# VectorE synchronisation around the low-part splits of the first SSM output weight pairs

A Trainium2 kernel in raw Bass, reviewed for correctness before it was run.

## The reference

~~~python
import math
import jax, jax.numpy as jnp
from jax import lax
import numpy as np
D_MODEL = 1024
BATCH = 1
SEQ = 512
DEPTH = 2
N_MIXERS = 2
SSM_GROUP = 16
SSM_GROUPS = D_MODEL // SSM_GROUP
SSM_STATE = 64
CONV_WIDTH = 3
FFN_HIDDEN = ((8 * D_MODEL + 3 * 256 - 1) // (3 * 256)) * 256
N_SSM_LAYERS = (DEPTH + 1) // 2
N_CONV_LAYERS = DEPTH // 2
RMS_EPS = 1e-6
DT_MIN = 1e-3
DT_MAX = 1e-1
def rms_norm(x, g):
    x32 = x.astype(jnp.float32)
    y = x32 * lax.rsqrt(jnp.mean(x32 * x32, axis=-1, keepdims=True) + RMS_EPS)
    return (y * g.astype(jnp.float32)).astype(x.dtype)
def modulate(h, shift, scale):
    return h * (1.0 + scale) + shift
def _ssm_combine(e1, e2):
    a1r, a1i, b1r, b1i = e1
    a2r, a2i, b2r, b2i = e2
    ar = a2r * a1r - a2i * a1i
    ai = a2r * a1i + a2i * a1r
    br = a2r * b1r - a2i * b1i + b2r
    bi = a2r * b1i + a2i * b1r + b2i
    return (ar, ai, br, bi)
def s5_mixer(h, a_re, a_im, log_step, b_re, b_im, c_re, c_im, d, w_out):
    bsz, seqlen, _ = h.shape
    f32 = jnp.float32
    u = h.astype(f32).reshape(bsz, seqlen, SSM_GROUPS, SSM_GROUP)
    lr = jnp.minimum(a_re.astype(f32), -1e-4)
    li = a_im.astype(f32)
    dt = jnp.exp(log_step.astype(f32))[:, None]
    mag = jnp.exp(lr * dt)
    abr = mag * jnp.cos(li * dt)
    abi = mag * jnp.sin(li * dt)
    den = lr * lr + li * li
    qr = ((abr - 1.0) * lr + abi * li) / den
    qi = (abi * lr - (abr - 1.0) * li) / den
    br, bim = b_re.astype(f32), b_im.astype(f32)
    bbar_re = qr[..., None] * br - qi[..., None] * bim
    bbar_im = qr[..., None] * bim + qi[..., None] * br
    bu_re = jnp.einsum('blgh,gph->blgp', u, bbar_re)
    bu_im = jnp.einsum('blgh,gph->blgp', u, bbar_im)
    a_r = jnp.broadcast_to(abr[None, None], (1, seqlen, SSM_GROUPS, SSM_STATE))
    a_i = jnp.broadcast_to(abi[None, None], (1, seqlen, SSM_GROUPS, SSM_STATE))
    _, _, xr, xi = lax.associative_scan(_ssm_combine, (a_r, a_i, bu_re, bu_im), axis=1)
    y = (jnp.einsum('ghp,blgp->blgh', c_re.astype(f32), xr)
         - jnp.einsum('ghp,blgp->blgh', c_im.astype(f32), xi))
    y = y.reshape(bsz, seqlen, D_MODEL) + d.astype(f32) * h.astype(f32)
    y = jax.nn.gelu(y).astype(h.dtype)
    val, gate = jnp.split(y @ w_out, 2, axis=-1)
    return val * jax.nn.sigmoid(gate)
def short_conv_mixer(h, w_in, conv_w, w_out):
    bg, cg, v = jnp.split(h @ w_in, 3, axis=-1)
    cv = cg * v
    conv = lax.conv_general_dilated(
        cv, conv_w[:, None, :].astype(cv.dtype), window_strides=(1,),
        padding=[(CONV_WIDTH - 1, 0)], dimension_numbers=('NWC', 'WIO', 'NWC'),
        feature_group_count=D_MODEL)
    return (bg * conv) @ w_out
def swiglu(h, w_in, w_out):
    g, u = jnp.split(h @ w_in, 2, axis=-1)
    return (jax.nn.silu(g) * u) @ w_out
def first_inputs(seed: int = 0) -> dict:
    key = jax.random.key(seed)
    ks = jax.random.split(key, 24)
    D, G, P, H, F = D_MODEL, SSM_GROUPS, SSM_STATE, SSM_GROUP, FFN_HIDDEN
    nrm = jax.random.normal
    x = nrm(ks[0], (BATCH, SEQ, D), jnp.float32)
    c = nrm(ks[1], (BATCH, D), jnp.float32)
    norm1_g = 1.0 + 0.02 * nrm(ks[2], (DEPTH, D), jnp.float32)
    norm2_g = 1.0 + 0.02 * nrm(ks[3], (DEPTH, D), jnp.float32)
    w_ada = 0.5 * D ** -0.5 * nrm(ks[4], (DEPTH, D, 6 * D), jnp.float32)
    b_ada = 0.01 * nrm(ks[5], (DEPTH, 6 * D), jnp.float32)
    n_idx = jnp.arange(P, dtype=jnp.float32)
    ssm_a_re = -0.5 + 0.01 * nrm(ks[6], (N_SSM_LAYERS, G, P), jnp.float32)
    ssm_a_im = math.pi * n_idx + 0.01 * nrm(ks[7], (N_SSM_LAYERS, G, P), jnp.float32)
    ssm_log_step = jax.random.uniform(ks[8], (N_SSM_LAYERS, G), jnp.float32,
                                      math.log(DT_MIN), math.log(DT_MAX))
    ssm_b_re = (2 * H) ** -0.5 * nrm(ks[9], (N_SSM_LAYERS, G, P, H), jnp.float32)
    ssm_b_im = (2 * H) ** -0.5 * nrm(ks[10], (N_SSM_LAYERS, G, P, H), jnp.float32)
    ssm_c_re = (2 * P) ** -0.5 * nrm(ks[11], (N_SSM_LAYERS, G, H, P), jnp.float32)
    ssm_c_im = (2 * P) ** -0.5 * nrm(ks[12], (N_SSM_LAYERS, G, H, P), jnp.float32)
    ssm_d = nrm(ks[13], (N_SSM_LAYERS, D), jnp.float32)
    ssm_w_out = D ** -0.5 * nrm(ks[14], (N_SSM_LAYERS, D, 2 * D), jnp.float32)
    conv_w_in = D ** -0.5 * nrm(ks[15], (N_CONV_LAYERS, D, 3 * D), jnp.float32)
    conv_w = CONV_WIDTH ** -0.5 * nrm(ks[16], (N_CONV_LAYERS, CONV_WIDTH, D), jnp.float32)
    conv_w_out = D ** -0.5 * nrm(ks[17], (N_CONV_LAYERS, D, D), jnp.float32)
    w_ffn_in = D ** -0.5 * nrm(ks[18], (DEPTH, D, 2 * F), jnp.float32)
    w_ffn_out = F ** -0.5 * nrm(ks[19], (DEPTH, F, D), jnp.float32)
    final_g = 1.0 + 0.02 * nrm(ks[20], (D,), jnp.float32)
    return {"x": x, "c": c, "norm1_g": norm1_g, "norm2_g": norm2_g,
            "w_ada": w_ada, "b_ada": b_ada,
            "ssm_a_re": ssm_a_re, "ssm_a_im": ssm_a_im, "ssm_log_step": ssm_log_step,
            "ssm_b_re": ssm_b_re, "ssm_b_im": ssm_b_im,
            "ssm_c_re": ssm_c_re, "ssm_c_im": ssm_c_im,
            "ssm_d": ssm_d, "ssm_w_out": ssm_w_out,
            "conv_w_in": conv_w_in, "conv_w": conv_w, "conv_w_out": conv_w_out,
            "w_ffn_in": w_ffn_in, "w_ffn_out": w_ffn_out, "final_g": final_g}
def first_block(x, c, norm1_g, norm2_g, w_ada, b_ada,
              ssm_a_re, ssm_a_im, ssm_log_step, ssm_b_re, ssm_b_im,
              ssm_c_re, ssm_c_im, ssm_d, ssm_w_out,
              conv_w_in, conv_w, conv_w_out,
              w_ffn_in, w_ffn_out, final_g):
    c_act = jax.nn.silu(c)
    for i in range(DEPTH):
        mods = c_act @ w_ada[i] + b_ada[i]
        sh1, sc1, g1, sh2, sc2, g2 = [m[:, None, :] for m in jnp.split(mods, 6, axis=-1)]
        h = modulate(rms_norm(x, norm1_g[i]), sh1, sc1)
        j = i // N_MIXERS
        if i % N_MIXERS == 0:
            mix = s5_mixer(h, ssm_a_re[j], ssm_a_im[j], ssm_log_step[j],
                           ssm_b_re[j], ssm_b_im[j], ssm_c_re[j], ssm_c_im[j],
                           ssm_d[j], ssm_w_out[j])
        else:
            mix = short_conv_mixer(h, conv_w_in[j], conv_w[j], conv_w_out[j])
        x = x + g1 * mix
        h = modulate(rms_norm(x, norm2_g[i]), sh2, sc2)
        x = x + g2 * swiglu(h, w_ffn_in[i], w_ffn_out[i])
    return rms_norm(x, final_g)
N_ATTN_LAYERS = (DEPTH + 1) // 2
N_HGRN_LAYERS = DEPTH // 2
ATTN_HEAD_DIM = 64
ATTN_HEADS = D_MODEL // ATTN_HEAD_DIM
DILATED_PATTERNS = ((128, 1), (512, 4), (2048, 16))
N_GROUPS = len(DILATED_PATTERNS)
ROPE_THETA = 10000.0
HGRN_EXPAND = 128
HGRN_HEADS = D_MODEL // HGRN_EXPAND
HGRN_DK = HGRN_EXPAND
HGRN_DV = D_MODEL // HGRN_HEADS
HGRN_CHUNK = 64
D_FF = 4 * D_MODEL
LN_EPS = 1e-5
DEEPNORM_ALPHA = (2 * DEPTH) ** 0.25
DEEPNORM_BETA = (8 * DEPTH) ** -0.25
F32 = jnp.float32
def layer_norm(x, g, b):
    xf = x.astype(F32)
    mu = jnp.mean(xf, axis=-1, keepdims=True)
    var = jnp.mean(jnp.square(xf - mu), axis=-1, keepdims=True)
    return ((xf - mu) * lax.rsqrt(var + LN_EPS) * g.astype(F32) + b.astype(F32)).astype(x.dtype)
def rotary(x, pos):
    e = x.shape[-1]
    half = e // 2
    inv = ROPE_THETA ** (-jnp.arange(half, dtype=F32) * (2.0 / e))
    ang = pos.astype(F32)[:, None] * inv[None, :]
    cos = jnp.cos(ang)[None, :, None, :]
    sin = jnp.sin(ang)[None, :, None, :]
    xf = x.astype(F32)
    x1, x2 = xf[..., :half], xf[..., half:]
    return jnp.concatenate([x1 * cos - x2 * sin, x2 * cos + x1 * sin], axis=-1).astype(x.dtype)
def dilated_window_attention(q, k, v, window, dilation):
    B, S, H, E = q.shape
    blk = window // dilation
    span = dilation * blk
    s_pad = -(-S // span) * span
    n = s_pad // dilation
    nb = n // blk
    pad = ((0, 0), (0, s_pad - S), (0, 0), (0, 0))
    def to_blocks(t):
        t = jnp.pad(t, pad).reshape(B, n, dilation, H, E).transpose(0, 2, 1, 3, 4)
        return t.reshape(B * dilation, nb, blk, H, E)
    def with_prev(t):
        prev = jnp.pad(t, ((0, 0), (1, 0), (0, 0), (0, 0), (0, 0)))[:, :-1]
        return jnp.concatenate([prev, t], axis=2)
    qb, kb, vb = to_blocks(q), to_blocks(k), to_blocks(v)
    kk, vv = with_prev(kb), with_prev(vb)
    s = jnp.einsum('znqhe,znkhe->znhqk', qb, kk).astype(F32) * (E ** -0.5)
    qi = jnp.arange(blk)[:, None]
    kj = jnp.arange(2 * blk)[None, :]
    dist = qi + blk - kj
    in_band = (dist >= 0) & (dist <= blk)
    kabs = jnp.arange(nb)[:, None, None] * blk + kj[None] - blk
    valid = in_band[None] & (kabs >= 0)
    s = jnp.where(valid[None, :, None], s, -jnp.inf)
    m = jnp.max(s, axis=-1, keepdims=True)
    p = jnp.exp(s - m)
    l = jnp.sum(p, axis=-1, keepdims=True)
    o = jnp.einsum('znhqk,znkhe->znqhe', (p / l).astype(v.dtype), vv)
    lse = (m + jnp.log(l))[..., 0].transpose(0, 1, 3, 2)
    def from_blocks(t):
        t = t.reshape(B, dilation, n, *t.shape[3:]).swapaxes(1, 2)
        return t.reshape(B, s_pad, *t.shape[3:])[:, :S]
    return from_blocks(o), from_blocks(lse)
def dilated_attention_mixer(x, w_in, w_out):
    B, S, _ = x.shape
    proj = (x @ w_in).reshape(B, S, N_GROUPS, 3, ATTN_HEADS, ATTN_HEAD_DIM)
    pos = jnp.arange(S)
    outs, lses = [], []
    for g, (window, dilation) in enumerate(DILATED_PATTERNS):
        q = rotary(proj[:, :, g, 0], pos)
        k = rotary(proj[:, :, g, 1], pos)
        o, lse = dilated_window_attention(q, k, proj[:, :, g, 2], window, dilation)
        outs.append(o)
        lses.append(lse)
    wts = jax.nn.softmax(jnp.stack(lses, axis=0), axis=0)
    o = jnp.einsum('gbsh,gbshe->bshe', wts, jnp.stack(outs, axis=0).astype(F32))
    return o.reshape(B, S, ATTN_HEADS * ATTN_HEAD_DIM).astype(x.dtype) @ w_out
def forget_lower_bounds(lb_logits):
    c = jnp.cumsum(jax.nn.softmax(lb_logits.astype(F32), axis=0), axis=0)
    return c - c[0]
def hgrn2_mixer(x, w_in, w_out, norm_g, lb):
    B, S, _ = x.shape
    H, K, V, C = HGRN_HEADS, HGRN_DK, HGRN_DV, HGRN_CHUNK
    nc = S // C
    q_raw, f_raw, i_raw = jnp.split(x @ w_in, [H * K, 2 * H * K], axis=-1)
    z = f_raw.astype(F32)
    log_f = jnp.logaddexp(jnp.log(lb), jnp.log1p(-lb) + jax.nn.log_sigmoid(z))
    key = (1.0 - lb) * jax.nn.sigmoid(-z)
    q = jax.nn.silu(q_raw.astype(F32))
    v = i_raw.astype(F32)
    def chunks(t, d):
        return t.reshape(B, nc, C, H, d).transpose(0, 3, 1, 2, 4)
    q, key, log_f, v = chunks(q, K), chunks(key, K), chunks(log_f, K), chunks(v, V)
    b = jnp.cumsum(log_f, axis=3)
    q_dec = q * jnp.exp(b)
    k_dec = key * jnp.exp(-b)
    causal = jnp.tril(jnp.ones((C, C), dtype=bool))
    a = jnp.where(causal, jnp.einsum('bhcid,bhcjd->bhcij', q_dec, k_dec), 0.0)
    o_intra = jnp.einsum('bhcij,bhcje->bhcie', a, v)
    b_last = b[:, :, :, -1:, :]
    kv = jnp.einsum('bhcjd,bhcje->bhcde', key * jnp.exp(b_last - b), v)
    chunk_decay = jnp.exp(b_last[:, :, :, 0, :])
    def step(state, inp):
        dec, kv_c = inp
        return dec[..., None] * state + kv_c, state
    s0 = jnp.zeros((B, H, K, V), F32)
    _, states = lax.scan(step, s0, (jnp.moveaxis(chunk_decay, 2, 0), jnp.moveaxis(kv, 2, 0)))
    o_inter = jnp.einsum('bhcid,cbhde->bhcie', q_dec, states)
    o = (o_intra + o_inter).transpose(0, 2, 3, 1, 4).reshape(B, S, H, V)
    o = o * lax.rsqrt(jnp.mean(o * o, axis=-1, keepdims=True) + RMS_EPS) * norm_g.astype(F32).reshape(H, V)
    return o.reshape(B, S, H * V).astype(x.dtype) @ w_out
def squared_relu_mlp(x, w_up, w_down):
    return jnp.square(jax.nn.relu(x @ w_up)) @ w_down
def second_inputs(seed: int = 0) -> dict:
    key = jax.random.key(seed)
    ks = jax.random.split(key, 13)
    d_attn_in = N_GROUPS * 3 * ATTN_HEADS * ATTN_HEAD_DIM
    d_attn_out = ATTN_HEADS * ATTN_HEAD_DIM
    d_hgrn_in = 2 * HGRN_HEADS * HGRN_DK + HGRN_HEADS * HGRN_DV
    d_hgrn_out = HGRN_HEADS * HGRN_DV
    nrm = lambda k, shape, scale: jax.random.normal(k, shape, F32) * scale
    return {
        'x': nrm(ks[0], (BATCH, SEQ, D_MODEL), 1.0),
        'attn_w_in': nrm(ks[1], (N_ATTN_LAYERS, D_MODEL, d_attn_in), D_MODEL ** -0.5),
        'attn_w_out': nrm(ks[2], (N_ATTN_LAYERS, d_attn_out, D_MODEL), d_attn_out ** -0.5 * DEEPNORM_BETA),
        'hgrn_w_in': nrm(ks[3], (N_HGRN_LAYERS, D_MODEL, d_hgrn_in), D_MODEL ** -0.5),
        'hgrn_w_out': nrm(ks[4], (N_HGRN_LAYERS, d_hgrn_out, D_MODEL), d_hgrn_out ** -0.5 * DEEPNORM_BETA),
        'hgrn_norm_g': 1.0 + nrm(ks[5], (N_HGRN_LAYERS, d_hgrn_out), 0.02),
        'lb_logits': nrm(ks[6], (DEPTH, HGRN_HEADS * HGRN_DK), 0.1),
        'ln_mix_g': 1.0 + nrm(ks[7], (DEPTH, D_MODEL), 0.02),
        'ln_mix_b': nrm(ks[8], (DEPTH, D_MODEL), 0.02),
        'ln_ffn_g': 1.0 + nrm(ks[9], (DEPTH, D_MODEL), 0.02),
        'ln_ffn_b': nrm(ks[10], (DEPTH, D_MODEL), 0.02),
        'ffn_w_up': nrm(ks[11], (DEPTH, D_MODEL, D_FF), D_MODEL ** -0.5),
        'ffn_w_down': nrm(ks[12], (DEPTH, D_FF, D_MODEL), D_FF ** -0.5 * DEEPNORM_BETA),
    }
def second_block(x, attn_w_in, attn_w_out, hgrn_w_in, hgrn_w_out, hgrn_norm_g, lb_logits,
              ln_mix_g, ln_mix_b, ln_ffn_g, ln_ffn_b, ffn_w_up, ffn_w_down):
    lbs = forget_lower_bounds(lb_logits)
    for i in range(DEPTH):
        j = i // N_MIXERS
        if i % N_MIXERS == 0:
            y = dilated_attention_mixer(x, attn_w_in[j], attn_w_out[j])
        else:
            y = hgrn2_mixer(x, hgrn_w_in[j], hgrn_w_out[j], hgrn_norm_g[j], lbs[i])
        x = layer_norm(DEEPNORM_ALPHA * x + y, ln_mix_g[i], ln_mix_b[i])
        y = squared_relu_mlp(x, ffn_w_up[i], ffn_w_down[i])
        x = layer_norm(DEEPNORM_ALPHA * x + y, ln_ffn_g[i], ln_ffn_b[i])
    return x
def setup_inputs(seed=0):
    out = dict(first_inputs(seed))
    for name, value in second_inputs(seed + 1).items():
        if name != "x":
            out[name + "_2"] = value
    return out
def reference(
    x, c, norm1_g, norm2_g, w_ada, b_ada, ssm_a_re, ssm_a_im, ssm_log_step, ssm_b_re, ssm_b_im,
    ssm_c_re, ssm_c_im, ssm_d, ssm_w_out, conv_w_in, conv_w, conv_w_out, w_ffn_in, w_ffn_out,
    final_g, attn_w_in_2, attn_w_out_2, hgrn_w_in_2, hgrn_w_out_2, hgrn_norm_g_2, lb_logits_2,
    ln_mix_g_2, ln_mix_b_2, ln_ffn_g_2, ln_ffn_b_2, ffn_w_up_2, ffn_w_down_2,
):
    x = first_block(
        x, c, norm1_g, norm2_g, w_ada, b_ada, ssm_a_re, ssm_a_im, ssm_log_step, ssm_b_re,
        ssm_b_im, ssm_c_re, ssm_c_im, ssm_d, ssm_w_out, conv_w_in, conv_w, conv_w_out, w_ffn_in,
        w_ffn_out, final_g,
    )
    return second_block(
        x, attn_w_in_2, attn_w_out_2, hgrn_w_in_2, hgrn_w_out_2, hgrn_norm_g_2, lb_logits_2,
        ln_mix_g_2, ln_mix_b_2, ln_ffn_g_2, ln_ffn_b_2, ffn_w_up_2, ffn_w_down_2,
    )
_drawn_inputs = setup_inputs
def setup_inputs(seed=0):
    import zlib
    import numpy as np
    out = dict(_drawn_inputs(seed))
    spreads = {}
    factors = {'norm1_g': 4.498,
     'norm2_g': 6.319,
     'b_ada': 2.91,
     'ssm_a_re': 64.0,
     'ssm_a_im': 47.384,
     'ssm_log_step': 55.64,
     'ssm_b_re': 64.0,
     'ssm_b_im': 64.0,
     'ssm_c_re': 64.0,
     'ssm_c_im': 64.0,
     'final_g': 2.819,
     'hgrn_norm_g_2': 24.077,
     'lb_logits_2': 8.0}
    for name, (base, spread) in spreads.items():
        noise = np.random.default_rng([zlib.crc32(name.encode()), seed]).standard_normal(out[name].shape)
        drawn = base * np.exp(spread * noise) if base else spread * noise
        out[name] = __import__('jax').numpy.asarray(drawn.astype(out[name].dtype))
    for name, factor in factors.items():
        out[name] = (out[name] * factor).astype(out[name].dtype)
    return out
~~~

## The kernel before

This version passed the check below.

Parts that the change does not touch are left out, as marked.

~~~python
import itertools
import math
from contextlib import ExitStack
import numpy as np
from concourse import mybir
from concourse.alu_op_type import AluOpType as ALU
F32 = mybir.dt.float32
F32R = mybir.dt.float32r
BF16 = mybir.dt.bfloat16
I32 = mybir.dt.int32
ACT = mybir.ActivationFunctionType
AX = mybir.AxisListType
P = 128
D = 1024
T = 512
KT = D // P
HALF = 4 * 512
FFN0 = 2816
FFN1 = 4096
DFF_CHUNKS0 = (8, 8, 6)
CL = 8
NC_S5 = T // CL
ALPHA = 4 ** 0.25
RMS_EPS, LN_EPS = 1e-6, 1e-5
N_ADA = 24
N_ADA_PE = 8
ADA2 = [8, 12, 13, 9, 14, 15, 10, 11, 16, 17, 18, 19] + list(range(20, 2 * N_ADA))
ADA2_END = (4, 8, 12, 12)
NEG = -1.0e30
KEY0 = (0, 0, 32, 64)
P_SSM = 0
P_FFN_A = P_SSM + 4
P_CONV = P_FFN_A + 17
P_CONVO = P_CONV + 8
P_FFN_B = P_CONVO + 2
P_ATTN = P_FFN_B + 17
P_ATTNO = P_ATTN + 24
P_FFN_C = P_ATTNO + 2
P_HGRN = P_FFN_C + 16
P_HGRNO = P_HGRN + 10
P_FFN_D = P_HGRNO + 2
N_PAIRS = P_FFN_D + 16
# ... lines 43 to 49 left out
HB = ((6, 0), (6, 0), (6, 4), (6, 4))
HO = ((6, 2), (6, 2), (6, 4), (6, 4))
HG_Q_ACC = (2, 0, 0, 0)
H2 = T // 2
LAST = {1: P_FFN_A - 1, 2: P_CONV - 1, 3: P_FFN_B - 1, 4: P_ATTN - 1, 5: P_FFN_C - 1, 6: P_HGRN - 1, 7: P_FFN_D - 1, 8: N_PAIRS - 1}
LN_INDEX = {5: 0, 6: 1, 7: 2, 8: 3}
# ... lines 56 to 93 left out
def build(nc, xT, xU, cT, cC, adap, adaw, bada, norms, s5a, s5bc, s5d, wstream, convw, lnp, hgn, lbl,
          rot, masks, hmask, consts, jsel, gsel, out):
    with ExitStack() as ctx:
        masks = masks.bitcast(BF16)
        def sem(name):
            return ctx.enter_context(nc.semaphore(name))
        def sb(name, shape, dt=F32, c=ctx):
            return c.enter_context(nc.sbuf_tensor(name, shape, dt))
        X = sb("X", [P, KT, T])
        cst = sb("cst", [P, 3 * P + 4])
        ident, ones_d, ones_h = cst[:, 0:P], cst[:, P:2 * P], cst[:, 2 * P:3 * P]
        MODS = sb("MODS", [P, 96])
        NRM = sb("NRM", [P, 5, KT])
        AM = sb("AM", [P, 4, KT])
        LNP = sb("LNP", [P, 8, KT])
        CW = sb("CW", [P, 3, KT])
        HG = sb("HG", [P, KT])
        LB = sb("LB", [P, 4, KT])
# ... lines 112 to 126 left out
        PS = ctx.enter_context(nc.psum_tensor("PS", [P, 8, 512], F32))
# ... lines 128 to 132 left out
        FG = sb("FG", [P, 2, 4, 8, 16], c=s5)
        Bb = sb("Bb", [P, 2, 2, 64], c=s5)
        pad = sb("pad", [P, 256], c=s5)
        AB_U = sb("AB_U", [P, 8, 16], c=s5)
        S5A = sb("S5A", [P, 3, 32], c=s5)
        prmi = sb("prmi", [P, 32], I32, c=s5)
        XU = sb("XU", [P, 64, NC_S5], c=s5)
        BC = sb("BC", [P, 4, 32, 16], c=s5)
        RHO = sb("RHO", [P, 32, NC_S5], c=s5)
# ... lines 142 to 145 left out
        PH = sb("PH", [P, 7, 32], c=s5)
        SH = sb("SH", [P, 7, 32], c=s5)
        ct = sb("ct", [P, 2 * T], c=s5)
        GS = sb("GS", [P, P + 8], c=s5)
# ... lines 150 to 153 left out
        CS = sb("CS", [P, 2, 32, NC_S5], c=s5)
        AP_ = sb("AP_", [P, 2, 9, 32], c=s5)
        QP = sb("QP", [P, 2, 8, 32], c=s5)
        nid = sb("nid", [P, P], F32R, c=s5)
        FT = sb("FT", [P, 2, 4, P], c=s5)
        KPX = sb("KPX", [80, 8 * 240], c=s5)
        KP = [KPX[64 * b:64 * b + 16, :].rearrange("p (g n) -> p g n", g=8) for b in range(2)]
        SD = KPX[32:48, 0:8 * P].rearrange("p (t n) -> p t n", t=8)
        MT = sb("MT", [P, 2, 8, P], c=s5)
        JS = MT[0:1, 0, :, :]
# ... lines 164 to 188 left out
        SQA = nv[:, 1, :]
        at = ExitStack()
        ROT = tmp[:, 2:4, :]
        MK = sb("MK", [P, 4, 512], BF16, c=at)
        QK = sb("QK", [P, 6, T], c=at)
        V0 = sb("V0", [P, 6, P], c=at)
        V12 = sb("V12", [P, 4, 2 * P], c=at)
        QKT = ([QKb[x // 2][:, x % 2, :] for x in range(6)], [QK[:, x, :] for x in range(6)])
        swp = (mu, Rn)
        Pr = (nv[:, 0, :], sq[:, 0, :])
        PTX = (QKb[3][:, :, :], nv[:, 1:3, :])
        PT7 = (nv[:, 1, :], nv[:, 2, :])
        V0T = sq[:, 1, :]
        RK = sb("RK", [P, 10], c=at)
        at.close()
        hg = ExitStack()
        HM = sb("HM", [P, 64], c=hg)
        HST = sb("HST", [P, 2, 3, 4], c=hg)
        RST = sb("RST", [P, T], c=hg)
# ... lines 208 to 218 left out
        HV = sb("HV", [P, 4, 256], c=hg)
        SS = (sb("SS", [P, 7, P], c=hg), nv[:, 0:2, :].rearrange("p a n -> p (a n)")[:, 0:7 * P].rearrange("p (c e) -> p c e", c=7))
# ... lines 221 to 238 left out
        c1_in, c2_copy = sem("c1_in"), sem("c2_copy")
        split_h = sem("split_h")
        split_l = sem("split_l")
        acc_ready = sem("acc_ready")
# ... lines 243 to 344 left out
        QPP = PS[:, 0, 0:384].rearrange("p (c j i) -> p c j i", c=2, j=8)
# ... lines 346 to 359 left out
        HID = {"A": 0, "CV": 22, "B": 30, "C": 52, "D": 84}
# ... lines 361 to 1077 left out
        def _(act):
            o = Order(act, a_ord)
            A = nc.scalar.activation
# ... lines 1081 to 1097 left out
            def split(p, widths):
                s = p % 2
                for h in range(2):
                    act.wait_ge(raw_in[h], 16 * (2 + p + 1))
                    if h == 0 and p >= 2:
                        act.wait_ge(acc_ready, 4 * (p - 1))
                    nc.scalar.copy(w_high(p, h, widths[h]), raw[:, h, 0:widths[h]]).then_inc(split_h, 1)
            def split_half(p, h):
                act.wait_ge(raw_in[h], 16 * (2 + p + 1))
# ... lines 1107 to 1110 left out
                w = half_width(p)[h]
                nc.scalar.copy(w_high(p, h, w), raw[:, h, 0:w]).then_inc(split_h, 1)
            SECOND = {2: P_CONV + 1, 5: P_FFN_C + 1, 7: P_FFN_D + 1}
            def ahead(p):
# ... lines 1115 to 1210 left out
            def split_first(h):
                act.wait_ge(raw_in[h], 16 * 3)
                nc.scalar.copy(w_high(0, h, HALF), raw[:, h, :]).then_inc(split_h, 1)
            def cast_second(h):
                if h == 0:
# ... lines 1216 to 1218 left out
                act.wait_ge(raw_in[h], 16 * 4)
                nc.scalar.copy(w_high(P_SSM + 1, h, HALF), raw[:, h, :]).then_inc(split_h, 1)
            act.wait_ge(bc_in, 16)
            s5_ft(0, 0)
# ... lines 1223 to 1558 left out
        def _(dve):
            o = Order(dve, v_ord)
            V_ = nc.vector
            TT, TS, STT = V_.tensor_tensor, V_.tensor_scalar, V_.scalar_tensor_tensor
            link, step, sync = o.link, o.step, o.sync
            def low(p, widths):
                s = p % 2
                for h in range(2):
                    dve.wait_ge(split_h, 2 * p + h + 1)
                    w = w_high(p, h, widths[h]).bitcast(F32)
                    TT(w_low(p, h, widths[h]), raw[:, h, 0:widths[h]], w, ALU.subtract).then_inc(split_l, 1)
            def low_half(p, h):
                dve.wait_ge(split_h, 2 * p + h + 1)
                w = half_width(p)[h]
                TT(w_low(p, h, w), raw[:, h, 0:w], w_high(p, h, w).bitcast(F32), ALU.subtract).then_inc(split_l, 1)
# ... lines 1574 to 1582 left out
            MAGIC = 12582912.0
# ... lines 1584 to 1606 left out
            turns, angles = prm[:, 18:24, :], PH[:, 1:7, :]
            step(TT(x, lr, dt, ALU.mult))
            link(TT(pr[4], li, dt, ALU.mult))
            step(TS(m, x, -87.3, None, ALU.is_ge))
            step(TS(r, x, -87.0, 88.0, ALU.max, ALU.min))
            link(TS(trn, pr[4], 1.0 / (2 * math.pi), MAGIC, ALU.mult, ALU.add))
            step(TS(q, r, 1.0 / math.log(2.0), MAGIC, ALU.mult, ALU.add))
            link(TS(trn, trn, -MAGIC, None, ALU.add))
            step(TS(n, q, -MAGIC, None, ALU.add))
            link(STT(ang, trn, -c1, pr[4], ALU.mult, ALU.add))
            step(STT(r, n, -0.693359375, r, ALU.mult, ALU.add))
            link(STT(ang, trn, -c2h, ang, ALU.mult, ALU.add))
            step(STT(r, n, 2.12194440e-4, r, ALU.mult, ALU.add))
            link(STT(ang, trn, -(c2 - c2h), ang, ALU.mult, ALU.add))
            step(TS(prmi[:, :], n, 127.0, 8388608.0, ALU.add, ALU.mult))
            step(TS(q, r, 1.0 / 5040, 1.0 / 720, ALU.mult, ALU.add))
            for k in range(1, 7):
                step(TS(PH[:, k, :], ang, float(2 ** (k + 2)), None, ALU.mult))
            step(TS(PH[:, 0, :], ang, 3.1415925, -3.1415925, ALU.min, ALU.max))
            sync()
            step(TT(s, m, prmi[:, :].bitcast(F32), ALU.mult))
            step(TT(q, q, r, ALU.mult))
            link(TS(turns, angles, 1.0 / (2 * math.pi), MAGIC, ALU.mult, ALU.add))
            step(STT(q, q, 1.0 / 120, r, ALU.add, ALU.mult))
            link(TS(turns, turns, -MAGIC, None, ALU.add))
            step(STT(q, q, 1.0 / 24, r, ALU.add, ALU.mult))
            link(STT(angles, turns, -c1, angles, ALU.mult, ALU.add))
            step(STT(q, q, 1.0 / 6, r, ALU.add, ALU.mult))
            link(STT(angles, turns, -c2h, angles, ALU.mult, ALU.add))
            step(STT(q, q, 0.5, r, ALU.add, ALU.mult))
            link(STT(angles, turns, -(c2 - c2h), angles, ALU.mult, ALU.add))
            TS(angles, angles, 3.1415925, -3.1415925, ALU.min, ALU.max).then_inc(s5_s["prm_v"], 1)
            link(STT(q, q, 1.0, r, ALU.add, ALU.mult))
            link(STT(pr[3], q, 1.0, s, ALU.add, ALU.mult))
            link(TT(pr[12], pr[3], pr[3], ALU.mult))
            link(TT(pr[12], pr[12], pr[12], ALU.mult))
            TT(pr[12], pr[12], pr[12], ALU.mult).then_inc(s5_s["prm_v"], 1)
            step(V_.memset(RHO[:, :, 0:1], 0.0))
            step(V_.memset(CS[:, 0, :, 0:1], 1.0))
            step(V_.memset(Xin[:, :, :, 0:1], 0.0))
            link(V_.memset(CS[:, 1, :, 0:1], 0.0))
            dve.wait_ge(s5_s["prm_a"], 2)
            rot_s = PS[:, 0, 0:448].rearrange("p (x k i) -> p x k i", x=2, k=7)
            sin, cos = rot_s[:, 0, 0, :], rot_s[:, 1, 0, :]
            link(TT(SH[:, :, :], SH[:, :, :], SH[:, :, :], ALU.mult))
            link(TS(rot_s[:, 1], SH[:, :, :], -2.0, 1.0, ALU.mult, ALU.add))
            ar, ai = AP_[:, 0, :, :], AP_[:, 1, :, :]
            step(V_.memset(ar[:, 0, :], 1.0))
            step(V_.memset(ai[:, 0, :], 0.0))
            step(TT(ar[:, 1, :], pr[3], cos, ALU.mult))
            link(TT(ai[:, 1, :], pr[3], sin, ALU.mult))
            TS(pr[16], ar[:, 1, :], -1.0, None, ALU.add).then_inc(s5_s["rot1"], 1)
            def double(k, lo, hi, products=True, sums=True):
                n, w = 1 << k, hi - lo
                def both(a):
                    return a.rearrange("p (o i) c -> p o i c", o=1).broadcast_to([P, 2, w, n])
                y = rot_s[:, :, k + 1, lo:hi].rearrange("p x (i o) -> p x i o", o=1).broadcast_to([P, 2, w, n])
                p0 = PS[:, 6:8, :].rearrange("p b n -> p (b n)")[:, 0:2 * w * n].rearrange("p (x i c) -> p x i c", x=2, i=w)
                p1 = ct[:, 0:2 * w * n].rearrange("p (x i c) -> p x i c", x=2, i=w)
                if products:
                    step(TT(p0, both(CS[:, 0, lo:hi, 0:n]), y, ALU.mult))
                    link(TT(p1, both(CS[:, 1, lo:hi, 0:n]), y, ALU.mult))
                if sums:
                    step(TT(CS[:, 0, lo:hi, n:2 * n], p0[:, 1], p1[:, 0], ALU.subtract))
                    link(TT(CS[:, 1, lo:hi, n:2 * n], p0[:, 0], p1[:, 1], ALU.add))
            for k in range(4):
                double(k, 0, 32)
            dve.wait_ge(nm_mm, 8)
            TS(PS[:, 7, :], PS[:, 7, :], RMS_EPS, None, ALU.add).then_inc(nm_v, 1)
            double(4, 0, 16)
            dve.wait_ge(s5_s["pw"], 1)
            qa = [PS[:, 6, 0:224].rearrange("p (j i) -> p j i", j=7), ct[:, 0:224].rearrange("p (j i) -> p j i", j=7)]
            for x in range(2):
                q0 = QP[:, 1 - x, 0, :].rearrange("p (o i) -> p o i", o=1).broadcast_to([P, 7, 32])
                step(TT(qa[x], AP_[:, x, 1:8, :], q0, ALU.mult))
            sync()
            TT(QP[:, 1, 1:8, :], qa[0], qa[1], ALU.add).then_inc(s5_s["tabi"], 1)
            dve.wait_ge(nm_r0, 1)
            link(STT(yv[:, :], yv[:, :], -0.5, PS[:, 7, :], ALU.mult, ALU.mult))
            STT(Rn[:, :], yv[:, :], 1.5, PS[:, 5, :], ALU.add, ALU.mult).then_inc(s5_s["rn"], 1)
            dve.wait_ge(s5_s["rn"], 1)
            def s5_uu(t):
                if t >= 4:
                    dve.wait_ge(s5_s["inter"], t - 3)
                if t == 2:
                    dve.wait_ge(xu2_in, 16)
                TT(U_s[:, t % 4], XU[:, 8 * t:8 * t + 8, :], PS[:, 0, 448:].rearrange("p (o c) -> p o c", o=1).broadcast_to([P, 8, NC_S5]),
                   ALU.mult).then_inc(s5_s["xu"], 1)
            def s5_f0(t):
                dve.wait_ge(s5_s["f"], t - 1)
                TT(FG[:, t % 2], qcoef_ps(t, 0), bmat(t, 0), ALU.mult).then_inc(s5_s["f0"], 1)
            def s5_f1(t):
                b = t % 2
                p0 = PS[:, 6, :].rearrange("p (i j h) -> p i j h", i=4, j=8)
                p1 = rt[:, :, :].rearrange("p x n -> p (x n)").rearrange("p (i j h) -> p i j h", i=4, j=8)
                coef = qcoef_ps if t >= 2 else qcoef
                step(TT(p0, coef(t, 0), bmat(t, 1), ALU.mult))
                link(TT(p1, coef(t, 1), bmat(t, 0), ALU.mult))
                if t >= 2:
                    dve.wait_ge(s5_s["tr"], 2 * t - 2)
                    dve.wait_ge(s5_s["bb"], t - 1)
                STT(Ft[:, b, 1].rearrange("p i j h -> p (i j h)"), PS[:, 6, :], -1.0, rt[:, :, :].rearrange("p x n -> p (x n)"),
                    ALU.mult, ALU.subtract).then_inc(s5_s["f1"], 1)
                dve.wait_ge(s5_s["f1"], t + 1)
            fl = "p i c -> p (i c)"
            def s5_states(t):
                def twice(a):
                    return a.rearrange("p (o n) -> p o n", o=1).broadcast_to([P, 2, 4 * NC_S5])
                co, si = (twice(CS[:, x, 4 * t:4 * t + 4, :].rearrange(fl)) for x in range(2))
                rho = RHO[:, 4 * t:4 * t + 4, :].rearrange(fl)
                S, Q = (PS[:, bank, :].rearrange("p (x n) -> p x n", x=2) for bank in (4, 6))
                dve.wait_ge(s5_s["inc"], t + 1)
                step(TT(Q, S, co, ALU.mult))
                step(TT(rt[:, :, :], S, si, ALU.mult))
                sync()
                step(TT(Q[:, 0], Q[:, 0], rt[:, 1], ALU.subtract))
                step(TT(Q[:, 1], Q[:, 1], rt[:, 0], ALU.add))
                sync()
                for c in range(2):
                    step(V_.tensor_tensor_scan(S[:, c], rho, Q[:, c], 0.0, ALU.mult, ALU.add))
                sync()
                step(TT(Q, S, co, ALU.mult))
                step(TT(rt[:, :, :], S, si, ALU.mult))
                sync()
                if t:
                    dve.wait_ge(s5_s["ie"], t)
                q, r2 = ([a[:, x].rearrange("p (i c) -> p i c", i=4) for x in range(2)] for a in (Q, rt))
                step(TT(Xin[:, 0, :, 1:], q[0], r2[1], ALU.add))
                step(TT(Xin[:, 1, :, 1:], q[1], r2[0], ALU.subtract))
                sync()
                dve.sem_inc(s5_s["xin"], 1)
            dve.wait_ge(bc_in, 16)
            dve.wait_ge(s5_s["tab"], 1)
            s5_f1(0)
            double(4, 16, 32)
            double(5, 0, 16)
            dve.wait_ge(s5_s["ru"], 1)
            link(V_.tensor_copy(PS[:, 0, 448:], PS[:, 5, 0:NC_S5]))
            dve.wait_ge(xu_in, 16)
            s5_uu(0)
            double(5, 16, 32, sums=False)
            dve.wait_ge(consts_in, 16 * 4)
            dve.wait_ge(s5_s["col"], 1)
            sums, bias = PS[:, 4, 0:16].rearrange("p (j a) -> p j a", j=4), bada_s[:, 0:16].rearrange("p (a j) -> p j a", a=4)
            step(TT(PS[:, 4, 40:48].rearrange("p (a j) -> p j a", a=2), sums[:, :, 0:2], bias[:, :, 0:2], ALU.add))
            link(TT(PS[:, 4, 24:32].rearrange("p (a j) -> p j a", a=2), sums[:, :, 2:4], bias[:, :, 2:4], ALU.add))
            link(STT(PS[:, 4, 32:40], PS[:, 4, 24:32], 1.0, NRM[:, 0, :], ALU.add, ALU.mult))
            TT(ABg[:, :, :], PS[:, 4, 32:48].rearrange("p (o x) -> p o x", o=1).broadcast_to([P, 8, 16]),
               GS[:, P:].rearrange("p (g o) -> p g o", o=1).broadcast_to([P, 8, 16]), ALU.mult).then_inc(s5_s["ab"], 1)
            double(5, 16, 32, products=False)
            dve.wait_ge(s5_s["sel"], 1)
            V_.tensor_copy(AB_U[:, :, :].rearrange("p g a -> p (g a)"), PS[:, 5, P:2 * P]).then_inc(s5_s["abu"], 1)
            sync()
            s5_f1(1)
            s5_uu(1)
            dve.wait_ge(s5_s["xu"], 2)
            dve.sem_inc(s5_s["dbl"], 1)
            dve.wait_ge(rho_done, 1)
            s5_states(0)
            dve.wait_ge(s5_s["qpp"], 1)
            s5_uu(2)
            for t in range(KT):
                if t + 3 < KT:
                    s5_f0(t + 3)
                if t + 2 < KT:
                    s5_f1(t + 2)
                if t + 3 < KT:
                    s5_uu(t + 3)
                if t + 1 < KT:
                    s5_states(t + 1)
            def ada2(a):
                if a < ADA2_END[3]:
                    dve.wait_ge(ada1_in[a % 3], 16 * (a // 3 + 1))
                else:
                    dve.wait_ge(ada2_in[a % 2], 16 * ((a - ADA2_END[3]) // 2 + 1))
                if a == ADA2_END[3]:
                    dve.wait_ge(c2_copy, 1)
                for m in range(2):
                    w = (adah[:, a % 3, :] if a < ADA2_END[3] else adab[:, a % 2, :])[:, m * D:(m + 1) * D]
                    x = 2 * ADA2[a] + m
                    ins = STT(w, w, 1.0, (c_act1 if a < ADA2_END[3] else c_act2)[:, :], ALU.mult, ALU.mult, accum_out=MODS[:, x:x + 1])
                    if m:
                        ins.then_inc(ada2_used, 1)
                    else:
                        step(ins)
            def add_square(n, k, h=0):
                f = first_halved(n)
                c = slice(0, T) if k < f else half(h)
                dve.wait_ge(nm_sq, squares_done(n, k, h))
                if k > 1:
                    dve.wait_ge(nm_sa, square_adds_done(n, k - 1, h))
                TT(SQA[:, c], SQA[:, c], sq[:, k % 2, c], ALU.add).then_inc(nm_sa, 1)
            for j in range(4):
                p = P_SSM + j
                if j == 0:
                    dve.wait_ge(late_in, 16 * 4)
                    dve.wait_ge(c1_in, 16 * 2)
                    dve.wait_ge(c2_act, 1)
                    ada2(0)
                    ada2(1)
                if j == 0:
                    dve.wait_ge(split_h, 2 * (p + 2))
                if j < 3:
                    ahead(p)
                for a in range(ADA2_END[j - 1] if j else 2, ADA2_END[j]):
                    ada2(a)
                dve.wait_ge(ada2_used, ADA2_END[j])
                link(TT(MODS[:, 16 + 2 * j:18 + 2 * j], MODS[:, 16 + 2 * j:18 + 2 * j], bada1[:, 2 * j:2 * j + 2], ALU.add))
                if j == 3:
                    link(TT(MODS[:, 24:40], MODS[:, 24:40], bada1[:, 8:24], ALU.add))
                    link(STT(AM[:, 1, :], MODS[:, 32:40], 1.0, NRM[:, 1, :], ALU.add, ALU.mult))
                    dve.wait_ge(c2_copy, 1)
                    dve.sem_inc(s5_s["mods"], 1)
                if j == 1:
                    add_square(1, 1)
                elif j:
                    add_square(1, 2 * j - 2)
                    add_square(1, 2 * j - 1)
                if j == 3:
                    low_half(P_FFN_A, 0)
                    break
                for m in range(2):
                    t = 2 * j + m
                    dve.wait_ge(hid_t, t + 1)
                    v = PS[:, 4 * (p % 2) + m, :]
                    STT(tmp[:, 2 + m, :], v, MODS[:, 16 + t:17 + t], tmp[:, m, :], ALU.mult, ALU.mult).then_inc(hid_f, 1)
                    dve.wait_ge(hid_f, t + 1)
                    TT(X[:, t, :], X[:, t, :], tmp[:, 2 + m, :], ALU.add).then_inc(nm_x, 1)
                dve.sem_inc(free_dve, 1)
            def gated_tile(m, h):
                p, t, c = P_SSM + 3, 6 + m, half(h)
                dve.wait_ge(hid_t, 6 + 2 * h + m + 1)
                STT(tmp[:, 2 + m, c], half_tile(p, h, 2 * m), MODS[:, 16 + t:17 + t], tmp[:, m, c], ALU.mult, ALU.mult).then_inc(hid_f, 1)
                dve.wait_ge(hid_f, 6 + 2 * h + m + 1)
                TT(X[:, t, c], X[:, t, c], tmp[:, 2 + m, c], ALU.add).then_inc(nm_x, 1)
            NORM = {
                1: (lambda k: AM[:, 1, k:k + 1], lambda k: MODS[:, 24 + k:25 + k], RMS_EPS),
                2: (lambda k: AM[:, 2, k:k + 1], lambda k: MODS[:, 48 + k:49 + k], RMS_EPS),
                3: (lambda k: AM[:, 3, k:k + 1], lambda k: MODS[:, 72 + k:73 + k], RMS_EPS),
                4: (lambda k: NRM[:, 4, k:k + 1], None, RMS_EPS),
                5: (lambda k: LNP[:, 0, k:k + 1], lambda k: LNP[:, 1, k:k + 1], LN_EPS),
                6: (lambda k: LNP[:, 2, k:k + 1], lambda k: LNP[:, 3, k:k + 1], LN_EPS),
                7: (lambda k: LNP[:, 4, k:k + 1], lambda k: LNP[:, 5, k:k + 1], LN_EPS),
                8: (lambda k: LNP[:, 6, k:k + 1], lambda k: LNP[:, 7, k:k + 1], LN_EPS)}
            AHEAD = 3
            def rstd(n, h, early=False):
                gain, bias, eps = NORM[n]
                ln, b, c = LN_INDEX.get(n), norm_bank(n, h), half(h)
                if ln is not None:
                    dve.wait_ge(nm_mean, 2 * ln + h + 1)
                    link(V_.tensor_copy(mu[:, c], PS[:, b + 1, c]))
                    link(STT(nv[:, 0, c], mu[:, c], -1.0, mu[:, c], ALU.mult, ALU.mult))
                    dve.wait_ge(nm_mm, 8 + halves_done(n, h))
                    STT(nv[:, 2, c], PS[:, b, c], eps, nv[:, 0, c], ALU.add, ALU.add).then_inc(nm_v, 1)
                    if n == 8:
                        for k in (0, 2):
                            step(TT(tmp[:, k:k + 2, c], X[:, k:k + 2, c], twice(mu[:, c]), ALU.subtract))
                    else:
                        for k in range(AHEAD):
                            step(TT(tmp[:, k % 4, c], X[:, k, c], mu[:, c], ALU.subtract))
                else:
                    dve.wait_ge(nm_mm, 8 + halves_done(n, h))
                    TS(nv[:, 2, c], PS[:, b, c], eps, None, ALU.add).then_inc(nm_v, 1)
                if not early:
                    rstd_end(n, h)
            def rstd_end(n, h):
                c = half(h)
                dve.wait_ge(nm_r0, 1 + halves_done(n, h))
                newton(Rn[:, c], nv[:, 2, c], nv[:, 0, c], nv[:, 1, c])
            def scaled(n, k, h):
                gain, bias, eps = NORM[n]
                c = half(h)
                t = tmp[:, k % 4, c]
                if n in LN_INDEX:
                    if k >= AHEAD:
                        link(TT(t, X[:, k, c], mu[:, c], ALU.subtract))
                    STT(t, t, gain(k), Rn[:, c], ALU.mult, ALU.mult).then_inc(nm_t, 1)
                else:
                    STT(t, X[:, k, c], gain(k), Rn[:, c], ALU.mult, ALU.mult).then_inc(nm_t, 1)
            def last_pair(k):
                c = half(0)
                t = tmp[:, k % 4:k % 4 + 2, c]
                if k >= 4:
                    dve.wait_ge(nm_l, normed_done(8, k - 3, 0))
                    link(TT(t, X[:, k:k + 2, c], twice(mu[:, c]), ALU.subtract))
                TT(t, t, twice(Rn[:, c]), ALU.mult).then_inc(nm_t, 2)
            def last_half():
                b, c = norm_bank(8, 1), half(1)
                dve.wait_ge(nm_mm, 8 + halves_done(8, 1))
                dve.wait_ge(nm_m2, 1)
                STT(nv[:, 2, c], PS[:, b, c], LN_EPS, mu[:, c], ALU.add, ALU.subtract).then_inc(nm_v, 1)
                for k in (0, 2):
                    step(TT(tmp[:, k:k + 2, c], X[:, k:k + 2, c], twice(PS[:, b + 1, c]), ALU.add))
                dve.wait_ge(nm_r0, 1 + halves_done(8, 1))
                newton(Rn[:, c], nv[:, 2, c], mu[:, c], nv[:, 1, c])
                for k in (0, 2):
                    TT(tmp[:, k:k + 2, c], tmp[:, k:k + 2, c], twice(Rn[:, c]), ALU.mult).then_inc(nm_t, 2)
                for i in range(2):
                    dve.wait_ge(nm_ctr, i + 1)
                    ins = TT(centred(i), centred(i), twice(Rn[:, c]), ALU.mult)
                    if i == 0:
                        ins.then_inc(nm_t, 2)
                    else:
                        link(ins)
                for k in (6, 7):
                    TS(X[:, k, c], centred(1)[:, k - 6, :], LNP[:, 6, k:k + 1], LNP[:, 7, k:k + 1], ALU.mult, ALU.add).then_inc(nm_y, 1)
            def lowp(n, k, h):
                gain, bias, eps = NORM[n]
                c = half(h)
                hh = Hh[:, k, :].bitcast(F32)
                dve.wait_ge(nm_h, normed_done(n, k, h))
                STT(Hl[:, k, c], tmp[:, k % 4, c], bias(k), hh[:, c], ALU.add, ALU.subtract).then_inc(nm_l, 1)
            def normed(n, h, ks):
                for k in ks:
                    if n == 8:
                        if k % 2 == 0:
                            last_pair(k)
                        continue
                    if k == 0:
                        scaled(n, 0, h)
                    if k + 1 < KT:
                        scaled(n, k + 1, h)
                    lowp(n, k, h)
            for m in range(2):
                gated_tile(m, 0)
            add_square(1, 6, 0)
            add_square(1, 7, 0)
            low_half(P_FFN_A, 1)
            rstd(1, 0)
            normed(1, 0, (0, 1))
            gated_tile(0, 1)
            normed(1, 0, (2, 3))
            gated_tile(1, 1)
            add_square(1, 6, 1)
            dve.wait_ge(nm_x, tiles_done(1, 7, 1))
            dve.sem_inc(free_dve, 1)
            normed(1, 0, range(4, KT))
            rstd(1, 1)
            normed(1, 1, range(KT))
            def last_down(p, n, add):
                ln = LN_INDEX.get(n)
                def tiles(k, h):
                    c = half(h)
                    if k == 6 and h == 1:
                        add_square(n, 4, 1)
                        add_square(n, 5, 1)
                    if k == 4 and h == 0:
                        for x in range(1, 4):
                            add_square(n, x)
                    if h:
                        dve.wait_ge(acc_ready, 4 * p + k - 2)
                    else:
                        dve.wait_ge(acc_half, half_tiles_before(n) + k // 2 - 1)
                    add(k, PS[:, 4 * (p % 2) + 2 * h + k // 2 - 2, :].rearrange("p (m n) -> p m n", m=2), c)
                    if ln is not None:
                        for x in (k, k + 1) if k == 4 or h == 0 else (k,):
                            dve.wait_ge(nm_x, tiles_done(n, x, h))
                            sync()
                            ins = TT(nv[:, 0, c], nv[:, 0, c], X[:, x, c], ALU.add)
                            if n == 8 and h == 1 and x == KT - 2:
                                link(ins)
                                STT(nv[:, 0, c], nv[:, 0, c], -1.0, X[:, KT - 1, c], ALU.mult, ALU.subtract).then_inc(nm_xs, 1)
                            elif x < KT - 1 - h:
                                step(ins)
                            else:
                                ins.then_inc(nm_xs, 1)
                    if k == 4 and h == 0:
                        add_square(n, 4, 0)
                        add_square(n, 5, 0)
                    if k == 6:
                        add_square(n, 6, h)
                        if h == 0:
                            add_square(n, 7, 0)
                ahead(p)
                tiles(4, 0)
                tiles(6, 0)
                rstd(n, 0)
                normed(n, 0, (0, 1))
                tiles(4, 1)
                normed(n, 0, (2, 3))
                tiles(6, 1)
                dve.wait_ge(nm_x, tiles_done(n, 7, 1))
                dve.sem_inc(free_dve, 1)
                normed(n, 0, range(4, KT))
                if n == 8:
                    last_half()
                    return
                rstd(n, 1)
                normed(n, 1, range(KT))
            def scaled_input(add):
                def low_part(k):
                    hh = Hh[:, k, :].bitcast(F32)
                    dve.wait_ge(nm_h, normed_done(4, k, 0))
                    STT(by_class(Hl[:, k, :]), X[:, k, :].rearrange("p (n r) -> p n r", r=4), NRM[:, 4, k:k + 1], by_class(hh),
                        ALU.mult, ALU.subtract).then_inc(nm_l, 2)
                def square_sum(k):
                    dve.wait_ge(nm_sq, squares_done(4, k, 0))
                    if k > 1:
                        dve.wait_ge(nm_sa, square_adds_done(4, k - 1, 0))
                    TT(SQA, SQA, sq[:, k % 2, :], ALU.add).then_inc(nm_sa, 1)
                def finished(k):
                    dve.wait_ge(acc_ready, 4 * (P_ATTN - 1) + k - 3)
# ... lines 2009 to 2370 left out
        def _(pool):
# ... lines 2372 to 2461 left out
            def first_low(h):
                pool.wait_ge(split_h, h + 1)
                TTg(w_low(0, h, HALF), raw[:, h, :], w_high(0, h, HALF).bitcast(F32), ALU.subtract).then_inc(split_l, 1)
            first_low(0)
# ... lines 2466 to 2489 left out
def layout(x, c, norm1_g, norm2_g, w_ada, b_ada, ssm_a_re, ssm_a_im, ssm_log_step, ssm_b_re, ssm_b_im, ssm_c_re, ssm_c_im,
# ... lines 2491 to 2586 left out
    a["rot"] = np.ascontiguousarray(np.stack([np.tile(cosr, (4, 1)), np.concatenate([-sinr, sinr, -sinr, sinr])], 1))
# ... lines 2588 to 2613 left out
NAMES = ["xT", "xU", "cT", "cC", "adap", "adaw", "bada", "norms", "s5a", "s5bc", "s5d", "wstream", "convw", "lnp", "hgn", "lbl",
         "rot", "masks", "hmask", "consts", "jsel", "gsel"]
def kernel(**inputs):
# ... lines 2617 to 2621 left out
    for name in NAMES:
        arr = arrays[name]
        feed[name] = arr
        args.append(nc.dram_tensor(name, arr.shape, mybir.dt.from_np(arr.dtype), kind="ExternalInput").ap())
    o = nc.dram_tensor("yT", (P, KT, T), F32, kind="ExternalOutput").ap()
# ... lines 2627 to 2631 left out
~~~

## The change

Each streamed weight half is split into a rounded high part, made by ScalarE, and a remainder, made by VectorE. GpSimd makes the remainder for pair 0. The change simplifies VectorE's entry into the SSM output projection: the `low` helper already waits on `split_h` for each half it reads, so the separate wait for both halves of the next pair is dropped. VectorE can then start on the first half of pair 1 as soon as that half has been cast.

~~~diff
--- before.py
+++ after.py
@@ -1803,10 +1803,8 @@
                     dve.wait_ge(c1_in, 16 * 2)
                     dve.wait_ge(c2_act, 1)
                     ada2(0)
                     ada2(1)
-                if j == 0:
-                    dve.wait_ge(split_h, 2 * (p + 2))
                 if j < 3:
                     ahead(p)
                 for a in range(ADA2_END[j - 1] if j else 2, ADA2_END[j]):
                     ada2(a)
~~~

## The check

The check is the build for the chip, then a run in the instruction-level simulator with its race detector on. The run must end, and the outputs must be finite and agree with the reference within bounds. The ways it can end:

A. it passes
B. a data race: two accesses to the same memory (SBUF, PSUM or DRAM) that nothing orders, a PSUM bank conflict among them
C. a semaphore race: a wait that different increments can meet, or an increment or clear that is not ordered with a wait and can change what the wait sees
D. deadlock or hang: instructions wait on each other for ever, whether the build finds the cycle, the simulator stops, or the run times out
E. NaN or inf turns up in an output or on the way
F. wrong values: finite, but they differ from the reference by more than the check allows
G. a read of memory that was never written or still holds another tile's data, or an access out of bounds
H. the build refuses the kernel: no space, an operand or instruction that the hardware rules do not allow, or a check of the builder such as low-precision accumulation
I. the chip stops the program with an error

## The review, before the run

**What the removed wait did.** It ran once, at `j == 0` with `p = P_SSM = 0`, as `split_h >= 4`. ScalarE increments `split_h` once per half: `split_first(0)` and `split_first(1)` give 1 and 2, and `cast_second(0)` and `cast_second(1)` give 3 and 4. The body of VectorE's `ahead` is not shown. The loop calls it for p = 0, 1, 2 and handles pair 4 with `low_half(P_FFN_A, ...)`, so `ahead(p)` must make the low parts of pair p+1. At `j == 0` that is pair 1, waiting 3 for half 0 and 4 for half 1.

**Data operands of pair 1: safe.** Half 0 of `low` reads `raw[:, 0]` and `w_high(1, 0)`. Both are ready at `split_h >= 3`, because `cast_second(0)` waits `raw_in[0] >= 64` and then writes the high part. Half 1 still waits for 4. After `ahead(0)` VectorE has seen `split_h >= 4` in both versions, so everything later is ordered as before. The only difference is that the half-0 subtraction and its `split_l` increment may run while `split_h` is 3.

**Memory reuse: probably safe.** `w_low(1, 0)` may lie over S5 storage. `cast_second` has a guarded `if h == 0:` block before its first write, and VectorE inherits its waits through `split_h >= 3`. A reader released only between casts 3 and 4 would be a data race, but nothing shown suggests one.

**`split_l`: the place of least trust.** It has two producers on different engines.
- GpSimd: `first_low(h)` ends in `.then_inc(split_l, 1)`, for pair 0, meant to be values 1 and 2.
- VectorE: `low` ends in `.then_inc(split_l, 1)`, for pair 1, meant to be values 3 and 4.

Consumers need to know which halves are done. The reload of `raw[:, 1]` with pair 1 must follow GpSimd's read of `raw[:, 1]` in `first_low(1)`, so it should wait `split_l >= 2`. TensorE's use of pair 0's second low half needs the same value.

With the old wait the chain closes. `split_h >= 4` means `cast_second(1)` ran, so `raw_in[1] >= 64`. That reload followed `split_l >= 2`, so both GpSimd increments preceded any VectorE increment.

Without it, VectorE's first increment needs only `split_h >= 3`. That implies `raw_in[0] >= 64`, hence the reload of `raw[:, 0]`, hence `split_l >= 1`, which is `first_low(0)` alone. `first_low(1)` is not in this chain. The value 2 can then be reached by `first_low(0)` plus VectorE's `low` for pair 1, half 0. A wait for 2 could release the reload while GpSimd still reads `raw[:, 1]`, or release TensorE before `w_low(0, 1)` is written.

In an ordinary run GpSimd may well finish first, because VectorE arrives after all S5 states and two `ada2` calls. Timing is not ordering, however. The Trainium skill's GPSIMD Engine Reference measures a two-input fp32 op of 2048 elements at about 4.5 µs, so each `first_low` is a long operation.

**Other orderings that might save it.** The waits left before `ahead(0)` are `late_in`, `c1_in`, `c2_act`, the `ada1_in` waits and those of the S5 phase. None names `first_low(1)` in the code shown. The omitted lines of `cast_second` or the weight loader could wait for both pair-0 low halves before half 0, which would make the removed wait redundant. The wait stood only at `j == 0`, exactly the hand-over from GpSimd to VectorE, which argues against that. From pair 2 on, one in-order VectorE stream makes all the increments.

**Closed points.** No increment was removed, so no threshold becomes unreachable and there is no deadlock. Shapes, dtypes, PSUM banks, numerics and allocation are unchanged. `ada2_used`, `hid_f`, `nm_x` and `free_dve` keep their counts.

Chances: A 18%, B 7%, C 71%, D 1%, E 0.5%, F 1%, G 1%, H 0.3%, I 0.2%.

Forecast: C.

## The result

The version failed with a semaphore race.

~~~text
SemaphoreRace: DVE (I-19305) increments semaphore 129:split_l from 2 to 3 and is not ordered after SP (I-23403)'s wait for it >= 2, which can be met by Pool (I-23307) (incremented it to 2) and also by this update: on hardware the wait may pass after either.
~~~

## The repair

A later version passed the same check. Against the failing version:

~~~diff
--- before.py
+++ after.py
@@ -1798,18 +1798,20 @@
                 TT(SQA[:, c], SQA[:, c], sq[:, k % 2, c], ALU.add).then_inc(nm_sa, 1)
             for j in range(4):
                 p = P_SSM + j
                 if j == 0:
                     dve.wait_ge(late_in, 16 * 4)
                     dve.wait_ge(c1_in, 16 * 2)
                     dve.wait_ge(c2_act, 1)
                     ada2(0)
                     ada2(1)
+                if j == 0:
+                    dve.wait_ge(raw_in[1], 16 * 4)
                 if j < 3:
                     ahead(p)
                 for a in range(ADA2_END[j - 1] if j else 2, ADA2_END[j]):
                     ada2(a)
                 dve.wait_ge(ada2_used, ADA2_END[j])
                 link(TT(MODS[:, 16 + 2 * j:18 + 2 * j], MODS[:, 16 + 2 * j:18 + 2 * j], bada1[:, 2 * j:2 * j + 2], ALU.add))
                 if j == 3:
                     link(TT(MODS[:, 24:40], MODS[:, 24:40], bada1[:, 8:24], ALU.add))
                     link(STT(AM[:, 1, :], MODS[:, 32:40], 1.0, NRM[:, 1, :], ALU.add, ALU.mult))
~~~

## Why

**The fault.** The change removed this wait, which stood at `j == 0` with `p = P_SSM = 0`:

`dve.wait_ge(split_h, 2 * (p + 2))`

It held VectorE for `split_h >= 4`, both halves of pair 1. Its side effect mattered more than the halves themselves.

**The counts.** `split_l` has two producers at this point. GpSimd's `first_low(h)` ends in `.then_inc(split_l, 1)` and makes values 1 and 2 for pair 0. VectorE's `low` and `low_half` end in the same increment, so its first one makes 3. The message agrees: Pool "incremented it to 2" and DVE increments "from 2 to 3". VectorE's body of `ahead` is left out. Value 3 is its first increment, which fits pair 1, half 0, in `ahead(0)`.

**The order that was lost.** SP waits for `split_l >= 2`. The natural purpose is to let pair 1 overwrite `raw[:, 1]` once `first_low(1)` has read it. SP's code is left out, so this is inferred from the helpers.

With the old wait, `split_h >= 4` meant `cast_second(1)` had run. That function waits `act.wait_ge(raw_in[h], 16 * 4)`, so `raw_in[1]` had reached 64. On this reading that load came after SP's wait, so SP's wait preceded VectorE's increment.

After the change, the wait shown in `low` for the first half is `dve.wait_ge(split_h, 2 * p + h + 1)`, which is 3 for p = 1, h = 0. That passes through `cast_second(0)` and `raw_in[0] >= 64`; for `raw_in[1]` the shown code gives only `split_first(1)`'s 48, the pair 0 load. The message confirms that nothing orders the increment after SP's wait for 2. The increment to 3 may therefore come before SP has passed that wait, and either update could meet it. In the run shown Pool had already made the value 2. The checker objects to the missing order, not to an observed wrong value.

**The repair.** One statement does the work:

`dve.wait_ge(raw_in[1], 16 * 4)`

It stands under `if j == 0:`, before `ahead(p)`. The value 64 needs the pair 1 load of the second raw half to have landed. If SP issues that load after its `split_l >= 2` wait, VectorE cannot increment `split_l` before SP has passed it. The diff contains nothing else. The version passed, which supports this reading of SP's code.

This is a cure by ordering, not a silencing: on this reading, VectorE's first increment now comes only after SP has finished waiting for the value 2. It is looser than the removed line, because it does not wait for ScalarE's second cast. `low` still waits for that at `split_h >= 4`.

**What stays open.** The message says VectorE's increment is not ordered after SP's wait. It also says that either update can meet that wait, GpSimd's increment to 2 or VectorE's. If some left-out wait had put GpSimd's increment to 2 first, the value 2 could not come from VectorE, contrary to the message. Whether TensorE's waits on `split_l` were also exposed is not shown.

## On a chip

It could do harm: if VectorE's increment arrived before `first_low(1)` finished, SP could pass its wait early and reload `raw[:, 1]` while GpSimd still reads it, giving wrong low parts for pair 0. This rests on the code, the message and the inferred purpose of SP's wait. No chip run is shown, and VectorE gets there only after much S5 work.

## The review in hindsight

The review was right, in the letter and in the place. The deciding step was to ask what the removed wait implied beyond the data `low` reads: "`split_h >= 4` means `cast_second(1)` ran, so `raw_in[1] >= 64`. That reload followed `split_l >= 2`". It then argued that 3 implies the pair 1 load of `raw_in[0]` but not that of `raw_in[1]`, so that `first_low(1)` is not in the shown chain. The repair waits on exactly that `raw_in[1]` value.

It named two possible consumers, the reload and TensorE. The message confirms only the SP wait. Its sentence "The value 2 can then be reached by `first_low(0)` plus VectorE's `low` for pair 1, half 0" agrees with the message, by which SP's wait for 2 can be met by Pool's increment and also by VectorE's. The review did say that omitted lines could supply an order.

## What to carry to other kernels

Before dropping a wait as redundant, follow what it implied through other engines, not only the operands of the next instruction. Where two engines increment one semaphore in turn, check that the second one's first increment is ordered after the first one's last increment, or after every wait for the first one's values. Look for a wait that stands only at the hand-over trip, as `if j == 0:` did here. A wait on something the consumer does after its own wait, such as the full completion of the load it issues, orders the increment after that one wait; check the semaphore's other consumers too.
